# A change to a kernel

A Trainium2 kernel in Tile. Each change is traced through the code before it is run; then its result is given, and at the end why.

## The inputs

From the reference program:

~~~python
D_MODEL = 1024
BATCH = 1
SEQ = 256
DEPTH = 2
N_META = 16
HG_HEADS = 8
HG_DK = 128
HG_DV = D_MODEL // HG_HEADS
HG_DIM_K = HG_HEADS * HG_DK
HG_DIM_V = HG_HEADS * HG_DV
CHUNK = 16
PAD_FRONT = (-N_META) % CHUNK
CONV_DIM = D_MODEL
CONV_WIDTH = 31
D_FF = 2816
N_EXPERTS = 8
TOP_K = 2
D_FF_EXPERT = 3584
N_DENSE = (DEPTH + 1) // 2
N_MOE = DEPTH // 2
DN_ALPHA = (2 * DEPTH) ** 0.25
DN_BETA = (8 * DEPTH) ** -0.25
LN_EPS = 1e-5
RMS_EPS = 1e-6
OFF_Q = 0
OFF_F = OFF_Q + HG_DIM_K
OFF_I = OFF_F + HG_DIM_K
OFF_OG = OFF_I + HG_DIM_V
OFF_CV = OFF_OG + HG_DIM_V
OFF_CG = OFF_CV + CONV_DIM
OFF_GA = OFF_CG + CONV_DIM
OFF_GB = OFF_GA + D_MODEL
IN_COLS = OFF_GB + D_MODEL
kernel_name = "hgrn2_conformer_gated_moe_deepnorm"
~~~

The reference program's inputs, by name, type and shape:

~~~text
x: float32 [1, 256, 1024]
meta_tokens: float32 [16, 1024]
ln_in_g: float32 [1024]
ln_in_b: float32 [1024]
w_in: float32 [2, 1024, 8192]
lower_bounds: float32 [2, 1024]
hg_norm_g: float32 [2, 1024]
w_hg_out: float32 [2, 1024, 1024]
conv_w: float32 [2, 31, 1024]
conv_b: float32 [2, 1024]
conv_ln_g: float32 [2, 1024]
conv_ln_b: float32 [2, 1024]
w_conv_out: float32 [2, 1024, 1024]
w_out: float32 [2, 1024, 1024]
ln1_g: float32 [2, 1024]
ln1_b: float32 [2, 1024]
ffn_w_gate: float32 [1, 1024, 2816]
ffn_w_up: float32 [1, 1024, 2816]
ffn_w_down: float32 [1, 2816, 1024]
moe_router: float32 [1, 1024, 8]
moe_w_gate: float32 [1, 8, 1024, 3584]
moe_w_up: float32 [1, 8, 1024, 3584]
moe_w_down: float32 [1, 8, 3584, 1024]
ln2_g: float32 [2, 1024]
ln2_b: float32 [2, 1024]
~~~

## The kernel

This version passes the check below. Parts that the changes do not touch are left out, as marked.

~~~python
from contextlib import ExitStack
import concourse.bass as bass
import concourse.tile as tile
from concourse import mybir
from concourse.masks import make_identity
F32 = mybir.dt.float32
F32R = mybir.dt.float32r
I32 = mybir.dt.int32
U8 = mybir.dt.uint8
AF = mybir.ActivationFunctionType
ALU = mybir.AluOpType
AX = mybir.AxisListType
PSUM = bass.MemoryType.PSUM
P = 128
D = 1024
KB = D // P
NM = 16
S = 256
T = NM + S
NH = 8
TAPS = 31
PADL = TAPS - 1
FF = 2816
NE = 8
FFE = 3584
ALPHA = 4.0 ** 0.25
LN_EPS = 1e-5
# ... lines 28 to 33 stand in the diff
MID = 3
BP = (2, 3, 3, 4)
ORD = (0, 0), (0, 1), (1, 0)
FIRST = NE - 1
ORDER = [0, 2, 3, 4, 5, 6, 7]
WIDE = [0] * 21 + [1] * 21
G23, GSL, GW = (0, 4), (2, 3), (3, 1)
LATE = 3
CUT = 768
WARM = 22, 4, 11, 14, 13
VECS = ["lower_bounds", "hg_norm_g", "conv_b", "conv_ln_g", "conv_ln_b",
        "ln1_g", "ln1_b", "ln2_g", "ln2_b"]
def f32(ap):
    return ap.bitcast(F32)
class Halves:
    def __init__(self, tiles):
        self.t = tiles
    def blk(self, b, lo=0, hi=None):
        t = self.t[b // 4]
        return t[:, b % 4, lo:t.shape[2] if hi is None else hi]
# ... lines 54 to 65 left out
class Tables:
    LOG, SIG, SILU = "natural_log_exp_and_others", "sigmoid_and_others", "silu_and_others"
    SETS = {AF.Exp: (LOG,), AF.Ln: (LOG,), AF.Sigmoid: (SIG,), AF.Silu: (SILU,), AF.Tanh: (SILU, SIG)}
# ... lines 69 to 75 left out
    def activation(self, out, in_, func, **k):
        self.need(func)
        return self.eng.activation(out, in_, func, **k)
class Trunk:
    def __init__(self, ctx, tc, I, out):
        self.ctx, self.tc, self.nc, self.I, self.out = ctx, tc, tc.nc, I, out
# ... lines 82 to 85 left out
        self.hs = pool("halves", 17)
# ... lines 87 to 90 left out
        self.ps = pool("psum", 3, space=PSUM)
# ... lines 92 to 94 left out
        self.stream, self.fill, self.pend = [], [], []
        self.t_pe = self.t_dve = 0.0
        self.V = Priced(self.nc.vector, self)
        self.A = Tables(self.nc.scalar)
    def name(self, s="t"):
        self.n += 1
        return f"{s}{self.n}"
    def half(self, n, dt=F32, nm="hs", k=4):
        return self.hs.tile([P, k, n], dt, tag="hs", name=self.name(nm))
    def wide(self, n):
        return self.hs.tile([P, 4, n], F32, tag="wide", name=self.name("wide"), bufs=2)
    def halves(self, n, dt=F32, nm="hs"):
        return Halves([self.half(n, dt, nm), self.half(n, dt, nm)])
    def tmp(self, shape, dt=F32):
        return self.tp.tile(shape, dt, tag="tmp", name=self.name("tmp"))
    def mm(self, shape=(P, 512)):
        return self.ps.tile(list(shape), F32, tag="mm", name=self.name("mm"))
    def ca(self, shape=(P, 512)):
        return self.pc.tile(list(shape), F32, tag="ca", name=self.name("ca"))
    def st(self, shape=(P, 512)):
        return self.pst.tile(list(shape), F32, tag="st", name=self.name("st"))
    def warm(self, n):
        ps = self.ca((P, P))
        for _ in range(n):
# ... lines 119 to 121 left out
    def pump(self):
        for _ in range(1 if self.fill else 2):
            if self.stream:
                try:
                    next(self.stream[0])
                except StopIteration:
                    self.stream.pop(0)
        self.t_dve = max(self.t_dve, self.t_pe - 6.0)
        while self.fill and self.t_dve < self.t_pe - 2.0:
            try:
                next(self.fill[0])
            except StopIteration:
                self.fill.pop(0)
    def drain(self):
        while self.stream:
            try:
                next(self.stream[0])
            except StopIteration:
                self.stream.pop(0)
    def finish_fill(self):
        while self.fill:
            try:
                next(self.fill[0])
            except StopIteration:
                self.fill.pop(0)
    def flush(self):
        pend, self.pend = self.pend, []
        for f in pend:
            f()
    def split_half(self, hi, lo, src):
        self.A.activation(hi, src, AF.Copy, scale=0.5)
        self.V.scalar_tensor_tensor(lo, src, 0.5, f32(hi), op0=ALU.mult, op1=ALU.subtract)
    def split(self, hi, lo, src, eng=None):
        self.A.activation(hi, src, AF.Copy)
        (eng or self.V).tensor_tensor(lo, src, f32(hi), op=ALU.subtract)
    def plan(self):
        I = self.I
        u = []
        def piece(w, a, b, c0):
            u.append(w[a:b, c0:c0 + CW].rearrange("(k p) n -> p k n", p=P))
# ... lines 162 to 168 left out
        def layer(l):
            wi = I["w_in"][l]
            mat = {n: (wi, i * D) for i, n in enumerate(["Q", "F", "I", "OG", "CV", "CG", "GA", "GB"])}
            mat["CO"], mat["HO"], mat["WO"] = [(I[n][l], 0) for n in ("w_conv_out", "w_hg_out", "w_out")]
            at = lambda n, j: (mat[n][0], mat[n][1] + j * CW)
# ... lines 174 to 177 left out
            while order:
                if order[0] in (("CG", 0), ("CO", 0)):
                    both(at(*order.pop(0)), at(*order.pop(0)))
# ... lines 181 to 197 left out
    def load_ahead(self, upto):
        while len(self.loaded) < min(upto, len(self.units)):
            src = self.units[len(self.loaded)]
            src = src() if callable(src) else src
            if self.in_hs(len(self.loaded)):
                t = self.hs.tile([P, GR], F32, tag="hs", name=self.name("raw"))
# ... lines 204 to 220 left out
            hi = self.wp.tile([P, GR], F32R, tag="whi", name=self.name("whi"))
            lo = self.wp.tile([P, GR], F32R, tag="wlo", name=self.name("wlo"))
# ... lines 223 to 241 left out
    def take(self, n):
        i = self.used
        self.used += n
        self.prep(self.used)
        return [(hi[:, k, :], lo[:, k, :]) for hi, lo in self.ready[i:i + n] for k in range(hi.shape[1])]
    def gemm(self, x, lo, n, evac, psums=None, start=True, stop=True, kmap=None, kouter=False, before=None):
# ... lines 248 to 251 left out
        ps = psums or [self.mm((P, n)) for _ in range(2)]
        its = [(i, c) for i in range(k) for c in range(2)] if kouter else [(i, c) for c in range(2) for i in range(k)]
        for j, (i, c) in enumerate(its):
# ... lines 255 to 258 left out
            first, last = start and i == 0, stop and i == k - 1
# ... lines 260 to 271 left out
    def gemm_both(self, x, n, evacs, other, before=None):
        nc = self.nc
        ps = [[f((P, n)) for _ in range(2)] for f in (self.mm, other)]
        for i in range(KB):
# ... lines 276 to 280 left out
            for part, y in ORD:
                for u in range(2):
                    for c in range(2):
                        first, last = i == 0 and (part, y) == ORD[0], i == KB - 1 and (part, y) == ORD[2]
# ... lines 285 to 294 left out
    def consts(self):
        nc, cp, I = self.nc, self.cp, self.I
        self.ident = cp.tile([P, P], F32, name="ident")
# ... lines 298 to 306 left out
        nc.gpsimd.iota(a, pattern=[[1, P]], base=0, channel_multiplier=0)
        nc.gpsimd.iota(b, pattern=[[0, P]], base=0, channel_multiplier=1)
# ... lines 309 to 326 left out
    def params(self):
        nc, cp, I = self.nc, self.cp, self.I
        first = self.tmp([2 * KB, P])
        for i, nm in enumerate(("ln_in_g", "ln_in_b")):
            nc.scalar.dma_start(first[i * KB:(i + 1) * KB], I[nm].rearrange("(b p) -> b p", p=P))
        raw = self.hs.tile([P, 5, P], F32, tag="hs", name="params")
# ... lines 333 to 404 left out
        nc, I = self.nc, self.I
# ... lines 406 to 408 left out
            t = self.hs.tile([P, D], F32, tag="hs", name=self.name("xt"))
# ... lines 410 to 417 left out
        (last, _, k), (t0, _, _), (t1, _, _) = self.xt
# ... lines 419 to 425 left out
        self.A.activation(t0, t0, AF.Identity, scale=rs0, bias=nm)
# ... lines 427 to 430 left out
        pt = self.st()
# ... lines 432 to 451 left out
    def norm_sums(self, s, r, first, eng=None):
# ... lines 453 to 472 left out
        self.A.activation(v, v, AF.Ln, bias=self.eps[:, 0:1])
        self.A.activation(rs, v, AF.Exp, scale=-0.5)
# ... lines 475 to 481 left out
    def post_norm(self, r, s, g, b):
# ... lines 483 to 502 left out
        self.A.activation(v, v, AF.Ln, bias=self.eps[:, 0:1])
        self.A.activation(rs, v, AF.Exp, scale=-0.5)
        for i in range(1, ahead):
            shift(i)
        low = []
# ... lines 508 to 525 left out
        self.A.activation(r.blk(i), f32(h[0].blk(i)), AF.Copy, scale=ALPHA)
# ... lines 527 to 529 left out
        self.V.tensor_tensor(x, x, ps, op=ALU.add)
        if b < KB - 1:
            self.norm_sums(s, x, b == 0)
    def conv(self, l, u, ready, s, t0, n, out):
        nc = self.nc
        cw = self.cw[l]
        for j in range(4):
# ... lines 537 to 540 left out
            for tap in range(TAPS):
                for c in range(2):
                    b = 2 * j + c
                    src = u.blk(b, t0 + tap, t0 + tap + n)
# ... lines 545 to 555 left out
        for _ in range(2):
# ... lines 557 to 573 left out
    def forget(self, l, j, f, k):
        def evac(i, ps):
            ff, kk = f[:, (2 * j + i) % 4, :], k[:, (2 * j + i) % 4, :]
            self.A.activation(ff, ps, AF.Sigmoid)
            self.A.activation(kk, ps, AF.Sigmoid, scale=-1.0)
            if l:
                lb, om = self.lb[:, 2 * j + i:2 * j + i + 1], self.omlb[:, 2 * j + i:2 * j + i + 1]
                self.A.activation(ff, ff, AF.Identity, scale=om, bias=lb)
                self.A.activation(kk, kk, AF.Copy, scale=om)
        return evac
    def values(self, i, ps, j):
# ... lines 585 to 588 left out
        def turn():
            pt = self.ca()
            for b in range(2):
                nc.tensor.transpose(pt[:, b * P:(b + 1) * P], self.vals[i][:, b * P:(b + 1) * P], self.ident)
            self.A.activation(self.v[:, :, 2 * j + i, :], pt[:, :S].rearrange("p (b v) -> p b v", b=2), AF.Copy)
            if a == 3:
                self.pend.append(turn_tail)
# ... lines 596 to 600 left out
    def attention(self, hf, f, k, q):
# ... lines 602 to 604 left out
        banks = {}
# ... lines 606 to 609 left out
        def products(h, r=1):
            b = banks[h, r] = []
            p = self.ca()
            n = P - h if h >= 8 else P
            at = 0
            for w in (slice(0, P), slice(P, S)):
                d = p[:n, at:at + 2 * P].rearrange("p (a n) -> p a n", a=4)
                qw = runs(q, w, h, r)
                for i in range(4):
                    nc.tensor.matmul(d[:, i, :], k[:, i, w.start:w.start + n], qw[:, i], start=True, stop=True)
                at += 2 * P
                b.append(d)
                self.t_pe += 0.8
            if h <= 8:
                d = self.ca((P, 2 * NM))[:4 * NM]
                nc.tensor.matmul(d, kt.rearrange("p a t -> p (a t)"), runs(q, slice(S, T), h, r), start=True, stop=True)
                b.append(d.rearrange("p (a n) -> p a n", a=4))
                self.t_pe += 0.2
# ... lines 628 to 642 left out
        def join(h):
            def parts(x):
# ... lines 645 to 649 left out
            last = lambda x: x[:, :, h - 1:h] if h <= 8 else x[:, :, :, h - 1:h]
            (fl, fr), (kl, _), (_, qr) = parts(f), parts(k), parts(q)
            fl, fr = last(fl), last(fr)
# ... lines 653 to 675 left out
        hs = (1, 2, 4, 8, 16, 32, 64)
        even, odd = [lambda x, r=r: x.rearrange("p a (m r) -> p a m r", r=2)[:, :, :, r] for r in range(2)]
        def times(x, y):
            V.tensor_tensor(x, x, y, op=ALU.mult)
# ... lines 680 to 730 left out
    def mixer(self, l, h, before=None, residual=None):
# ... lines 732 to 742 left out
        sg = {}
# ... lines 744 to 827 left out
    def ffn(self, h):
# ... lines 829 to 832 left out
        hid = Halves(gh), Halves(gl)
# ... lines 834 to 867 left out
    def spread_rows(self, *names):
# ... lines 869 to 874 left out
        def part(r, dst):
# ... lines 876 to 881 left out
    def router_weights(self):
# ... lines 883 to 887 left out
        part = cp.tile([P, 2, NE], F32, name="rwp")
# ... lines 889 to 898 left out
        res += [self.hs.tile([P, D], F32, tag="wide", name=self.name("res"), bufs=2) for _ in range(2)]
# ... lines 900 to 908 left out
    def out_proj1(self, mx, res):
        nc = self.nc
        st = self.cp.tile([P, 2, 4, 6], F32, name="st1")
        lt = [self.st((P, NE)) for _ in range(2)]
        self.logit = self.cp.tile([P, 2, NE], F32, name="logit")
        def logits(j):
            pt = self.ca((P, 2, 2, P))
            for i in range(2):
                for tt in range(2):
                    k = 2 * j + i
                    nc.tensor.transpose(pt[:, i, tt, :], res[tt][:, k * P:(k + 1) * P], self.ident)
            t = self.tmp([P, 2, S])
            self.A.activation(t, pt.rearrange("p i t n -> p i (t n)"), AF.Copy)
            def f():
                for i in range(2):
                    k = 2 * j + i
                    for tt in range(2):
                        nc.tensor.matmul(lt[tt], t[:, i, tt * P:(tt + 1) * P], self.rw[:, 0, k, :], start=k == 0, stop=k == KB - 1)
            return f
        late = []
        for j in range(4):
            w = self.take(2)
            ps = [self.mm((P, CW)) for _ in range(2)]
            def products(k, tt):
                a = mx[0].blk(k, tt * P, (tt + 1) * P), mx[1].blk(k, tt * P, (tt + 1) * P)
                nc.tensor.matmul(ps[tt], a[0], w[k][0], start=k == 0, stop=False)
                nc.tensor.matmul(ps[tt], a[0], w[k][1], start=False, stop=False)
                nc.tensor.matmul(ps[tt], a[1], w[k][0], start=False, stop=k == KB - 1)
            if j == 0:
                for k in range(KB):
                    for tt in range(2):
                        products(k, tt)
            for tt in range(2):
                for k in range(KB if j else 0):
                    products(k, tt)
                v = res[tt][:, j * CW:(j + 1) * CW]
                nc.vector.tensor_tensor(v, ps[tt], v, op=ALU.add)
                nc.vector.bn_stats(st[:, tt, j, :], v)
                if tt == 0:
                    self.flush()
                    self.prep(self.used + SPLIT - 2)
                    if j:
                        late.append(logits(j - 1))
                elif late:
                    late.pop()()
# ... lines 954 to 957 left out
        for tt in range(2):
            nc.vector.bn_aggr(mv[:, tt], st[:, tt].rearrange("p c s -> p (c s)"))
        self.A.activation(rs, mv[:, :, 1], AF.Ln, bias=self.eps[:, 0:1])
        self.A.activation(rs, rs, AF.Exp, scale=-0.5)
# ... lines 962 to 965 left out
        w, z = slice(0, CUT), slice(CUT, D)
        def centre(tt, c):
            v.scalar_tensor_tensor(res[tt][:, c], res[tt][:, c], mv[:, tt, 0:1], g[:, c], op0=ALU.subtract, op1=ALU.mult)
        def scale(tt, c):
            v.scalar_tensor_tensor(res[tt][:, c], res[tt][:, c], rs[:, tt:tt + 1], b[:, c], op0=ALU.mult, op1=ALU.add)
# ... lines 971 to 973 left out
        centre(1, slice(0, D))
# ... lines 975 to 977 left out
        nc.gpsimd.tensor_tensor(res[0][:, w], res[0][:, w], b[:, w], op=ALU.add)
        for tt in range(2):
            lg = self.logit[:, tt]
            v.scalar_tensor_tensor(lg, lt[tt], rs[:, tt:tt + 1], self.rsum[:, 1], op0=ALU.mult, op1=ALU.add)
            v.scalar_tensor_tensor(lg, self.rsum[:, 0], nm[:, tt:tt + 1], lg, op0=ALU.mult, op1=ALU.add)
        self.affine = [lambda: scale(1, slice(0, D)), lambda: (centre(0, z), scale(0, z))]
        return res
    def moe_consts(self):
        nc, cp, I = self.nc, self.cp, self.I
        self.iota = cp.tile([P, 2 * P], F32, name="iota")
        nc.gpsimd.iota(self.iota, pattern=[[1, 2 * P]], base=0, channel_multiplier=0, allow_small_or_imprecise_dtypes=True)
        self.fold = cp.tile([P, SLIM], F32, name="fold")
        for i in range(2):
            nc.vector.tensor_copy(self.fold[i * SLIM:(i + 1) * SLIM], self.ident[i * SLIM:(i + 1) * SLIM, i * SLIM:(i + 1) * SLIM])
        self.count_all, self.count_before = [cp.tile([P, P], F32R, name=nm) for nm in ("count_all", "count_before")]
        t = self.tmp([P, P])
# ... lines 994 to 1002 left out
        self.rt = cp.tile([P, KB, NE], F32, name="rt")
        nc.gpsimd.dma_start(self.rt, I["moe_router"][0].rearrange("(k p) e -> p k e", p=P))
    def rank(self, out, x):
        v = self.nc.vector
        n = x.shape[1]
        sh = [P, n, NE, NE]
        gt, eq = self.tmp(sh), self.tmp(sh)
        xj, xe = x[:, :, None, :].to_broadcast(sh), x[:, :, :, None].to_broadcast(sh)
        v.tensor_tensor(eq, xj, xe, op=ALU.is_equal)
        v.tensor_tensor(gt, xj, xe, op=ALU.is_gt)
        v.tensor_tensor(eq, eq, self.tie[:, None].to_broadcast(sh), op=ALU.mult)
        v.tensor_tensor(gt, gt, eq, op=ALU.add)
        v.tensor_reduce(out, gt, axis=AX.X, op=ALU.add)
    def route(self):
        nc, cp = self.nc, self.cp
        v = nc.vector
        small = lambda nm, sh, dt=F32: cp.tile(sh, dt, name=nm)
# ... lines 1020 to 1022 left out
        nt, pp = self.st((P, 1, NE)), self.ca((P, 2, NE))
# ... lines 1024 to 1030 left out
        key, self.key = small("key", [P, 2, NE]), small("keyp", [P, 2, NE])
        v.scalar_tensor_tensor(key, pp, 1.0, f32(sel), op0=ALU.add, op1=ALU.mult)
        v.tensor_scalar(key, key, -1.0, None, op0=ALU.add)
        cnt = small("cnt", [P, 1, NE])
        at = small("at", [P, NE, NE])
        def sorted_by_count(out, x):
            n = x.shape[1]
            t = self.tmp([P, n, NE, NE])
            v.tensor_tensor(t, at[:, None].to_broadcast([P, n, NE, NE]), x[:, :, None, :].to_broadcast([P, n, NE, NE]),
                            op=ALU.mult)
            v.tensor_reduce(out, t, axis=AX.X, op=ALU.add)
        by, er = small("by", [P, 1, NE]), small("er", [P, 1, NE])
        ei, n = small("ei", [P, 2, NE]), small("ein", [P, 2, NE], I32)
        self.index, self.expert, self.count = n[:, 0], {}, n[:, 1]
        def ranks():
            v.tensor_copy(cnt, nt)
            v.tensor_copy(by, cnt)
            v.memset(by[:, :, FIRST:FIRST + 1], 2.0 * S)
            self.rank(er, by)
        def experts():
            v.tensor_tensor(at, er.to_broadcast([P, NE, NE]), self.iota[:, :NE, None].to_broadcast([P, NE, NE]), op=ALU.is_equal)
            sorted_by_count(ei[:, 0:1], self.iota[:, None, :NE])
            sorted_by_count(ei[:, 1:2], cnt)
            v.tensor_copy(n, ei)
        order = [ranks, experts, lambda: sorted_by_count(self.key, key), lambda: self.overflow(ei[:, 1])]
        exps, rest = self.gates(lg, f32(sel), sorted_by_count)
        self.exps, self.late = exps, [*order, rest]
# ... lines 1058 to 1069 stand in the diff
        mx, ex, sm = small("mx", [P, 2]), small("ex", [P, 2, NE]), small("sm", [P, 2])
        self.gate = small("gatep", [P, 2, NE])
        def exps():
            v.tensor_reduce(mx, lg, axis=AX.X, op=ALU.max)
            v.tensor_tensor(ex, lg, mx[:, :, None].to_broadcast([P, 2, NE]), op=ALU.subtract)
            self.A.activation(ex, ex, AF.Exp)
            self.A.need(AF.Silu)
        def rest():
            v.tensor_tensor(ex, ex, sel, op=ALU.mult)
            v.tensor_reduce(sm, ex, axis=AX.X, op=ALU.add)
            v.reciprocal(sm, sm)
            v.tensor_tensor(ex, ex, sm[:, :, None].to_broadcast([P, 2, NE]), op=ALU.mult)
            sorted_by_count(self.gate, ex)
# ... lines 1083 to 1090 left out
    def moe_units(self, seq):
        I = self.I
        def piece(kind, p, g, h):
            e = self.expert_of(p)
            e = bass.ds(e, 1) if p else slice(e, e + 1)
            if kind == "d":
                r = (4 * g + h) * P
                src = I["moe_w_down"][0, e, r:r + P, :]
            else:
                src = I["moe_w_gate" if kind == "g" else "moe_w_up"][0, e, 2 * h * P:(2 * h + 2) * P, g * 512:(g + 1) * 512]
            return src.rearrange("e (k p) n -> p (e k) n", p=P)
        return [lambda a=(kind, p, g, h): piece(*a) for kind, p, g in seq for h in range(4)]
    @staticmethod
    def moe_seq(positions, wide=(), last=None):
        extra = [(kind, 1, g) for g in range(G) for kind in "gud"]
        wide = list(wide)
        seq = []
        for p in positions:
            for g in range(G):
                seq += [("g", p, g), ("u", p, g)]
                if g and (p != last or g < G - LATE):
                    seq.append(("d", p, g - 1))
                for _ in range(wide.pop(0) if wide else 0):
                    seq.append(extra.pop(0))
            seq += [("d", p, g) for g in range(G - 1 if p != last else G - LATE - 1, G)]
        return seq
# ... lines 1117 to 1126 stand in the diff
        n = len(ps)
        per = D // (n * P)
        xs, box = {}, {"left": KB}
        def slice_(k):
            def f():
                if k % per == 0:
                    xs[k // per] = self.hs.tile([P, per, n, P], F32R, tag="hs", name=self.name("xg"))
                oh = box["oh"]
                pt = self.ca((P, n, 2, SLIM))
                for part in range(2):
                    for tt in range(2):
                        nc.tensor.matmul(pt[:, :, part, :], self.parts[part][tt][:, k * P:(k + 1) * P],
                                         oh[:, tt], start=tt == 0, stop=tt == 1)
                dst = xs[k // per][:, k % per].rearrange("p n (a s) -> p n a s", a=2)
                def evac():
                    box["left"] -= 1
                    if k % 2:
                        self.A.activation(dst, pt, AF.Copy)
                    else:
                        nc.vector.tensor_copy(dst, pt)
                self.pend.append(evac)
                if now:
                    self.flush()
            return f
        for i, p in enumerate(ps):
            self.x[p] = [lambda k, i=i: xs[k // per][:, k % per, i, :], box, i]
        todo = [lambda: box.update(oh=self.one_hot(ps, key, SLIM))] + [slice_(k) for k in range(KB)]
# ... lines 1154 to 1156 left out
        else:
            self.tasks += todo
    def gather(self, ps, key, width, now=False, first=None):
        nc = self.nc
        n = len(ps) * width
        per = D // width
        xs, box = {}, {"left": KB}
        def tiles():
            box["oh"] = self.one_hot(ps, key, width)
            for p in ps:
                for part in range(2):
                    for j in range(KB // per):
                        xs[p, part, j] = self.hs.tile([P, per, width], F32R, tag="hs", name=self.name("xg"))
            if first:
                first()
        def slice_(kk, part):
            def f():
                src, oh = self.parts[part], box["oh"]
                pt = self.ca((P, 2, len(ps), width))
                for i in range(2):
                    k = 2 * kk + i
                    for tt in range(2):
                        nc.tensor.matmul(pt[:, i], src[tt][:, k * P:(k + 1) * P], oh[:, tt], start=tt == 0, stop=tt == 1)
                def evac():
                    box["left"] -= 1
                    for i, p in enumerate(ps):
                        dst = xs[p, part, 2 * kk // per][:, 2 * kk % per:2 * kk % per + 2, :]
                        if part:
                            self.A.activation(dst, pt[:, :, i], AF.Copy)
                        else:
                            nc.vector.tensor_copy(dst, pt[:, :, i])
                self.pend.append(evac)
                if now:
                    self.flush()
            return f
        for i, p in enumerate(ps):
            self.x[p] = [[lambda k, part=part, p=p: xs[p, part, k // per][:, k % per, :] for part in range(2)], box, i]
        todo = [tiles] + [slice_(kk, part) for part in range(2) for kk in range(4)]
        if now:
            for f in todo:
# ... lines 1197 to 1268 stand in the diff
        for s, y in zip(self.sum, ys):
            for c in range(2):
                w = s[:, c * 512:(c + 1) * 512]
                if g == 0:
                    self.A.activation(w, y[c], AF.Copy)
                else:
                    self.nc.vector.tensor_tensor(w, w, y[c], op=ALU.add)
# ... lines 1276 to 1316 stand in the diff
            return
        s = self.sg[p]
        def turn():
            pt = self.ca((P, 2, 4, SLIM))
            for j, x in enumerate((s, t)):
                for i in range(4):
# ... lines 1323 to 1329 stand in the diff
                self.hid[p, g] = fs
            self.pend.append(act)
        self.pend2.append(turn)
    def turned(self, oh, i, m, keep=False):
        x = f32(oh[:, :, i])
        box = []
        if oh.shape[3] == SLIM:
            t = self.tmp([P, 2, 2, SLIM])
            self.nc.vector.tensor_copy(t, x[:, :, None, :].to_broadcast([P, 2, 2, SLIM]))
            x = t.rearrange("p t a s -> p t (a s)")
        def turn():
            box.append(self.four(F32R)[:, :m * 2 * P].rearrange("p (m t s) -> p m t s", m=m, t=2) if keep else
                       self.tmp([P, m, 2, P], F32R))
            pt = self.ca((P, m, 2, P))
            for j in range(m):
                for tt in range(2):
                    self.nc.tensor.transpose(pt[:, j, tt, :], x[:, tt, j * P:(j + 1) * P], self.ident)
            self.pend.append(lambda: self.A.activation(box[0], pt, AF.Copy))
        return box, turn
    def turn_ahead(self, p):
        _, box, i = self.x[p]
        self.ot[p], turn = self.turned(box["oh"], i, 1, True)
        self.tasks.append(turn)
    def finish(self, p):
        nc = self.nc
        ys = self.y.pop(p)
        _, box, i = self.x[p]
        oh = box["oh"]
        width = oh.shape[3]
        parts = []
        for y in ys:
            yh, yl = [self.hs.tile([P, D], F32R, tag="hs", name=self.name("ys")) if self.y_hs or len(ys) == 2 else self.four(F32R)
                      for _ in range(2)]
            for c in range(2):
                w = slice(c * 512, (c + 1) * 512)
                self.split(yh[:, w], yl[:, w], y[c])
            parts.append((yh, yl))
        m = len(ys)
        if p in self.ot:
            ot, todo = self.ot.pop(p), []
        else:
            ot, turn = self.turned(oh, i, m)
            todo = [turn]
        def back(tt, c):
            def f():
                w = slice(c * 512, (c + 1) * 512)
                z = self.ca((P, 512))
                k = 0
                for j in range(m):
                    for part in parts[j]:
                        nc.tensor.matmul(z, ot[0][:, j, tt, :], part[:, w], start=k == 0, stop=k == 2 * m - 1)
                        k += 1
                a = self.acc[tt][:, w]
                self.pend.append(lambda: nc.vector.scalar_tensor_tensor(a, z, self.gate[:, tt, p:p + 1], a,
                                                                        op0=ALU.mult, op1=ALU.add))
            return f
        work = todo + [back(tt, c) for tt in range(2) for c in range(2)]
        self.tasks = self.tasks + work if p == 1 else work + self.tasks
    def second(self):
        late, self.pend2 = self.pend2, []
# ... lines 1390 to 1395 stand in the diff
            while self.x[p][1]["left"]:
                if self.pend:
                    self.flush()
                else:
                    self.tasks.pop(0)()
            self.moe_item(kind, p, g, p in wide, p in slim)
            self.second()
            for i in range(4 if n < ahead else 1):
                if self.tasks:
                    if i:
                        self.flush()
                    self.tasks.pop(0)()
                    if n < ahead:
                        self.flush()
        while self.pend or self.pend2 or self.tasks:
            self.flush()
            self.second()
            if self.tasks:
                self.tasks.pop(0)()
    def moe(self, ht):
        nc = self.nc
        self.x, self.y, self.hid, self.sg, self.tasks, self.pend2, self.acc = {}, {}, {}, {}, [], [], ht
        late = []
        self.prep(self.used + SPLIT, late)
        key = self.route()
        slim = range(4, NE)
        seq = self.moe_seq(ORDER, WIDE, ORDER[-1])
        hh, hl = [[self.hs.tile([P, D], F32R, tag="hs", name=self.name("hp")) for _ in range(2)] for _ in range(2)]
        self.A.activation(hh[1], ht[1], AF.Copy)
        w, z = slice(0, CUT), slice(CUT, D)
        def rest():
            self.A.activation(hh[0][:, w], ht[0][:, w], AF.Copy)
            self.affine[1]()
            self.A.activation(hh[0][:, z], ht[0][:, z], AF.Copy)
            low = lambda eng, tt, c: eng.tensor_tensor(hl[tt][:, c], ht[tt][:, c], f32(hh[tt][:, c]), op=ALU.subtract)
            low(nc.vector, 1, slice(0, D))
            low(nc.gpsimd, 0, w)
            low(nc.vector, 0, z)
            self.exps()
            for f in late:
                f()
        self.parts = hh, hl
        self.gather([0], key, CAP, True, rest)
        self.tasks += [lambda tt=tt: self.A.activation(ht[tt], ht[tt], AF.Copy, scale=ALPHA) for tt in range(2)]
        self.ot, self.y_hs = {}, False
        self.units += self.moe_units(seq[21:])
# ... lines 1442 to 1448 stand in the diff
        self.last_stats(ht)
    def moe_rest(self, ht):
        nc = self.nc
        self.sum, self.sg, self.x, self.y = None, {}, {}, {}
# ... lines 1453 to 1468 stand in the diff
                            self.gather_slim([p], key2, now=True)
                            self.moe_run(seq, {}, slim=[p])
            self.A.need(AF.Ln)
            self.last_stats(ht)
        with self.tc.manual_schedule():
            self.last_norm(ht)
    def last_stats(self, r):
        for tt in range(2):
            for c in range(2):
                self.nc.vector.bn_stats(self.stats[:, tt, c], r[tt][:, c * 512:(c + 1) * 512])
    def last_norm(self, r):
        nc, V = self.nc, self.nc.vector
        mv, rs, nm = self.moments
        g, b = self.gb["ln2_g"], self.gb["ln2_b"]
        for tt in range(2):
            V.bn_aggr(mv[:, tt], self.stats[:, tt, 0:2].rearrange("p c s -> p (c s)"))
        self.A.activation(rs, mv[:, :, 1], AF.Ln, bias=self.eps[:, 0:1])
        self.A.activation(rs, rs, AF.Exp, scale=-0.5)
        w, z = slice(0, CUT), slice(CUT, D)
        for tt in range(2):
# ... lines 1489 to 1494 left out
            nc.gpsimd.tensor_tensor(r[tt][:, z], r[tt][:, z], b[:, z], op=ALU.add)
            V.scalar_tensor_tensor(r[tt][:, w], r[tt][:, w], rs[:, tt:tt + 1], b[:, w], op0=ALU.mult, op1=ALU.add)
            nc.sync.dma_start(out[:, w], r[tt][:, w])
            nc.sync.dma_start(out[:, z], r[tt][:, z])
    def setup(self):
        for _ in range(3):
# ... lines 1501 to 1506 left out
        for _ in range(4):
            yield
        total()
    def run(self):
# ... lines 1511 to 1519 left out
        with self.tc.manual_schedule():
# ... lines 1521 to 1533 left out
            def before(i):
                if i + 2 <= KB:
                    block(i + 2)
            self.stream.append(self.setup())
# ... lines 1538 to 1544 left out
        self.mp = self.ctx.enter_context(self.tc.tile_pool(name="moe", bufs=2))
# ... lines 1546 to 1556 left out
def kernel(**inputs):
# ... lines 1558 to 1562 left out
    for name in _INS:
        a = np.ascontiguousarray(inputs[name])
        arrays[f"in_{name}_dram"] = a
        aps[name] = nc.dram_tensor(f"in_{name}_dram", a.shape, mybir.dt.from_np(a.dtype), kind="ExternalInput").ap()
    out = nc.dram_tensor("out_0_dram", (1, S, D), F32, kind="ExternalOutput").ap()
# ... lines 1568 to 1571 left out
~~~

## The check

Each version is built for the chip and then run in the instruction-level simulator with its race detector on. The run must end, and the outputs must be finite and agree with the reference within bounds. A version can fail by a data race, a semaphore race, a deadlock, NaN or inf, wrong values, a read of memory that it has not written, or a refusal by the build. The simulator fills memory that was never written with NaN and refuses most reads of bytes that still belong to an earlier tile. Tile gives a tile its slot at its first write; tiles of one tag take their slots in the order in which the code first writes them, while other ready work may be reordered; a deadlock over slots is found when the kernel is built. The race detector takes semaphore waits and drains, with what follows from them, as order. Queue order serves between TensorE's matmuls and transposes, except in the row-tile case below; on another engine it does not order a compute instruction's write after an earlier compute instruction's read, whatever the distance. It also counts as data races, when nothing orders them, two engines on one PSUM bank and 32-partition quadrant, reads included; two matmuls from different row tiles of one tiling mode into one bank and quadrant; and two Pool instructions in which different Q7 cores both read or both write the same 16 partitions, the cores being counted from each operand's start partition. A wait on an engine's compute instruction covers its earlier compute instructions. Most reads of SBUF or PSUM bytes last written under another tensor's name are refused, padding included.

## Change 1, to the kernel above

~~~diff
--- before.py
+++ after.py
@@ -28,6 +28,7 @@
 RMS_EPS = 1e-6
 G = FFE // 512
 CW, CAP, SLIM, GR = 256, 128, 64, 1024
+FULL, SECOND = CAP + SLIM, "second"
 RAW, SPLIT, DENSE = 6, 6, 244
 AHEAD, EXTRA, END = DENSE + 6, 6, 340
 PIECES = DENSE + 8 * 12 * G
@@ -1058,12 +1059,12 @@
         return key[:, :, FIRST:FIRST + 1]
     def overflow(self, count):
         v = self.nc.vector
-        t = self.tmp([P, 3])
+        t = self.tmp([P, 4])
         self.over = self.cp.tile([P, 1], I32, name="over")
-        for j, (p, cap) in enumerate(((0, CAP), (2, CAP), (4, SLIM))):
+        for j, (p, cap) in enumerate(((0, CAP), (1, FULL), (2, CAP), (4, SLIM))):
             v.tensor_scalar(t[:, j:j + 1], count[:, p:p + 1], -float(cap), 0.0, op0=ALU.add, op1=ALU.max)
-        v.tensor_tensor(t[:, 0:1], t[:, 0:1], t[:, 1:2], op=ALU.add)
-        v.tensor_tensor(self.over, t[:, 0:1], t[:, 2:3], op=ALU.add)
+        v.tensor_tensor(t[:, 0:2], t[:, 0:2], t[:, 2:4], op=ALU.add)
+        v.tensor_tensor(self.over, t[:, 0:1], t[:, 1:2], op=ALU.add)
     def gates(self, lg, sel, sorted_by_count):
         nc, v = self.nc, self.nc.vector
         small = lambda nm, sh: self.cp.tile(sh, F32, name=nm)
@@ -1117,10 +1118,12 @@
     def one_hot(self, ps, key, width):
         n = len(ps)
         oh = self.mp.tile([P, 2, n, width], F32R, tag="oh", name=self.name("oh"), bufs=3)
-        sh = [P, n, width]
+        parts = [(0, FULL, 0), (FULL, width, CAP)] if width > CAP else [(0, width, 0)]
         for tt in range(2):
-            self.nc.vector.tensor_tensor(oh[:, tt], self.iota[:, None, :width].to_broadcast(sh),
-                                         key[:, tt, ps[0]:ps[-1] + 1, None].to_broadcast(sh), op=ALU.is_equal)
+            for a, b, c in parts:
+                sh = [P, n, b - a]
+                self.nc.vector.tensor_tensor(oh[:, tt, :, a:b], self.iota[:, None, c:c + b - a].to_broadcast(sh),
+                                             key[:, tt, ps[0]:ps[-1] + 1, None].to_broadcast(sh), op=ALU.is_equal)
         return oh
     def gather_slim(self, ps, key, now=False):
         nc = self.nc
@@ -1197,72 +1200,94 @@
                 f()
         else:
             self.tasks += todo
+    def gather_lanes(self, p, key):
+        nc = self.nc
+        xs, box = {}, {"left": KB}
+        def tiles():
+            box["oh"] = self.one_hot([p], key, 2 * CAP)
+            for part in (0, 1, SECOND):
+                xs[part] = self.hs.tile([P, KB, P], F32R, tag="hs", name=self.name("xg"))
+        def slice_(kk, part):
+            def f():
+                src, oh = self.parts[part], box["oh"]
+                pt = self.ca((P, 2, 2 * CAP))
+                for i in range(2):
+                    k = 2 * kk + i
+                    for tt in range(2):
+                        nc.tensor.matmul(pt[:, i], src[tt][:, k * P:(k + 1) * P], oh[:, tt, 0], start=tt == 0, stop=tt == 1)
+                def evac():
+                    box["left"] -= 1
+                    b = slice(2 * kk, 2 * kk + 2)
+                    a = slice(part * SLIM, (part + 1) * SLIM)
+                    for dst, v in ((xs[part][:, b], pt[:, :, :CAP]), (xs[SECOND][:, b, a], pt[:, :, CAP:FULL])):
+                        if part:
+                            self.A.activation(dst, v, AF.Copy)
+                        else:
+                            nc.vector.tensor_copy(dst, v)
+                self.pend.append(evac)
+            return f
+        self.x[p] = [[lambda k, part=part: xs[part][:, k, :] for part in range(2)], box, 0]
+        self.x[SECOND] = [lambda k: xs[SECOND][:, k, :], box, 0]
+        self.tasks += [tiles] + [slice_(kk, part) for part in range(2) for kk in range(4)]
     def moe_item(self, kind, p, g, wide, slim):
         nc = self.nc
+        lanes = [(p, False), (SECOND, True)] if wide else [(p, slim)]
         if kind == "d" and wide:
             self.y[p] = [[self.ca((P, 512)) for _ in range(2)], [self.mm((P, 512)) for _ in range(2)]]
         elif kind == "d" and g == 0:
             self.y[p] = [[self.st((P, 512)) for _ in range(2)]]
-        while kind == "d" and (p, g) not in self.hid:
+        while kind == "d" and any((q, g) not in self.hid for q, _ in lanes):
             self.flush()
             self.second()
         if kind != "d":
-            x = self.x[p][0]
-            banks = [self.mm((P, 512)) for _ in range(2 if wide else 1)]
-        if kind == "d":
-            f = self.hid.pop((p, g))
+            banks = [self.mm((P, 512)) for _ in lanes]
+        else:
+            hid = [self.hid.pop((q, g)) for q, _ in lanes]
         near = kind == "d" and p != NE - 1 and g == G - 2 and not wide
         for h in range(4):
-            w = self.take(1)
+            (whi, wlo), *more = self.take(1)
             if kind == "d":
-                whi, wlo = w[0]
-                for j, y in enumerate(self.y[p]):
-                    for c in range(2):
-                        cc = slice(c * 512, (c + 1) * 512)
-                        if slim:
-                            nc.tensor.matmul(y[c], f[:, h], whi[:, cc], start=h + g == 0, stop=False)
-                            nc.tensor.matmul(y[c], f[:, h], wlo[:, cc], start=False, stop=h == 3 and g == G - 1)
-                            continue
-                        a, b = [x[:, h, j * P:(j + 1) * P] for x in f]
-                        first, last = h == 0 and (wide or g == 0), h == 3 and (wide or g == G - 1)
-                        nc.tensor.matmul(y[c], a, whi[:, cc], start=first, stop=False)
-                        nc.tensor.matmul(y[c], a, wlo[:, cc], start=False, stop=False)
-                        nc.tensor.matmul(y[c], b, whi[:, cc], start=False, stop=last)
+                first, last = h == 0 and (wide or g == 0), h == 3 and (wide or g == G - 1)
+                for c in range(2):
+                    cc = slice(c * 512, (c + 1) * 512)
+                    high, low = [], []
+                    for (_, thin), y, f in zip(lanes, self.y[p], hid):
+                        high += [(y[c], f[:, h])] if thin else [(y[c], f[0][:, h]), (y[c], f[1][:, h])]
+                        low += [(y[c], f[:, h] if thin else f[0][:, h])]
+                    self.products(high, low, whi[:, cc], wlo[:, cc], first, last)
             else:
-                for j in range(4 if wide else 1):
-                    for i, (whi, wlo) in enumerate(w):
-                        first, last = h == 0 and i == 0, h == 3 and i == 1
-                        if slim:
-                            nc.tensor.matmul(banks[0], x(2 * h + i), whi, start=first, stop=False)
-                            nc.tensor.matmul(banks[0], x(2 * h + i), wlo, start=False, stop=last)
-                            continue
-                        a, b = x[0](2 * h + i), x[1](2 * h + i)
-                        if wide:
-                            dst = banks[j // 2][:, (j % 2) * CW:(j % 2 + 1) * CW]
-                            cc = slice(j * P, (j + 1) * P)
-                            first = first and j % 2 == 0
-                            nc.tensor.matmul(dst, whi[:, cc], a, start=first, stop=False, skip_group_check=True)
-                            nc.tensor.matmul(dst, whi[:, cc], b, start=False, stop=False, skip_group_check=True)
-                            nc.tensor.matmul(dst, wlo[:, cc], a, start=False, stop=last, skip_group_check=True)
-                        else:
-                            nc.tensor.matmul(banks[0], a, whi, start=first, stop=False)
-                            nc.tensor.matmul(banks[0], b, whi, start=False, stop=False)
-                            nc.tensor.matmul(banks[0], a, wlo, start=False, stop=last)
+                for i, (whi, wlo) in enumerate([(whi, wlo), *more]):
+                    high, low = [], []
+                    for (q, thin), d in zip(lanes, banks):
+                        x, k = self.x[q][0], 2 * h + i
+                        high += [(d, x(k))] if thin else [(d, x[0](k)), (d, x[1](k))]
+                        low += [(d, x(k) if thin else x[0](k))]
+                    self.products(high, low, whi, wlo, h == 0 and i == 0, h == 3 and i == 1)
             if h in ((0, 2) if near else (1,)):
                 self.flush()
             if near and h == 1:
                 self.second()
             self.prep(self.used + SPLIT - 1)
-        if slim and kind != "d":
-            self.pend.append(lambda: self.fold_parts(kind, p, g, banks[0]))
-        elif kind == "g":
-            self.pend.append(lambda: self.silu(p, g, banks))
-        elif kind == "u":
-            self.pend.append(lambda: self.times(p, g, banks, wide))
-        elif wide:
-            self.pend.append(lambda: self.gain(p, g, self.y[p]))
-        elif g == G - 1:
-            self.pend.append(lambda: self.finish(p))
+        if kind == "d":
+            if wide:
+                self.pend.append(lambda: self.gain(p, g, self.y[p]))
+            elif g == G - 1:
+                self.pend.append(lambda: self.finish(p))
+            return
+        for (q, thin), d in zip(lanes, banks):
+            if thin:
+                self.pend.append(lambda q=q, d=d: self.fold_parts(kind, q, g, d))
+            elif kind == "g":
+                self.pend.append(lambda q=q, d=d: self.silu(q, g, d))
+            else:
+                self.pend.append(lambda q=q, d=d: self.times(q, g, d))
+    def products(self, high, low, whi, wlo, first, last):
+        seen = []
+        for d, x in high:
+            self.nc.tensor.matmul(d, x, whi, start=first and not any(d is e for e in seen), stop=False)
+            seen.append(d)
+        for d, x in low:
+            self.nc.tensor.matmul(d, x, wlo, start=False, stop=last)
     def gain(self, p, g, ys):
         if g == 0:
             self.sum = [self.four(F32) for _ in ys]
@@ -1276,41 +1301,38 @@
         if g == G - 1:
             self.y[p] = [[s[:, c * 512:(c + 1) * 512] for c in range(2)] for s in self.sum]
             self.finish(p)
-    def silu(self, p, g, banks):
-        t = self.four(F32) if len(banks) == 2 else self.tmp([P, 512])
-        for i, b in enumerate(banks):
-            self.A.activation(t[:, i * 512:(i + 1) * 512], b, AF.Silu)
+    def silu(self, p, g, bank):
+        t = self.lane_tmp(p)
+        self.A.activation(t, bank, AF.Silu)
         self.sg[p] = t
+    def lane_tmp(self, p):
+        if p == SECOND:
+            t, self.shared = self.shared, None
+            return t[:, 512:]
+        if not (p == 1 and self.lanes):
+            return self.tmp([P, 512])
+        self.shared = self.four(F32)
+        return self.shared[:, :512]
     def four(self, dt):
         return self.mp.tile([P, D], dt, tag="four", name=self.name("four"), bufs=6)
-    def times(self, p, g, banks, wide):
-        nc = self.nc
-        if wide:
-            f = self.four(F32)
-            for i, b in enumerate(banks):
-                nc.vector.tensor_tensor(f[:, i * 512:(i + 1) * 512], self.sg[p][:, i * 512:(i + 1) * 512], b, op=ALU.mult)
-            fh, fl = [self.hs.tile([P, 4, CW], F32R, tag="hs", name=self.name("fw")) for _ in range(2)]
+    def times(self, p, g, bank):
+        nc = self.nc
+        f = self.lane_tmp(p)
+        nc.vector.tensor_tensor(f, self.sg[p], bank, op=ALU.mult)
+        fs = self.hs.tile([P, 2, 4, P], F32R, tag="hs", name=self.name("fs"))
+        fh, fl = fs[:, 0], fs[:, 1]
+        def turn():
+            pt = self.ca((P, 4, P))
+            for i in range(4):
+                nc.tensor.transpose(pt[:, i, :], f[:, i * P:(i + 1) * P], self.ident)
             def split():
-                self.split(fh, fl, f.rearrange("p (b n) -> p b n", b=4))
+                self.split(fh, fl, pt)
                 self.hid[p, g] = fh, fl
-            self.pend2.append(split)
-        else:
-            f = self.tmp([P, 512])
-            nc.vector.tensor_tensor(f, self.sg[p], banks[0], op=ALU.mult)
-            fs = self.hs.tile([P, 2, 4, P], F32R, tag="hs", name=self.name("fs"))
-            fh, fl = fs[:, 0], fs[:, 1]
-            def turn():
-                pt = self.ca((P, 4, P))
-                for i in range(4):
-                    nc.tensor.transpose(pt[:, i, :], f[:, i * P:(i + 1) * P], self.ident)
-                def split():
-                    self.split(fh, fl, pt)
-                    self.hid[p, g] = fh, fl
-                self.pend.append(split)
-            self.pend2.append(turn)
+            self.pend.append(split)
+        self.pend2.append(turn)
     def fold_parts(self, kind, p, g, bank):
         nc = self.nc
-        t = self.tmp([P, 512])
+        t = self.lane_tmp(p)
         self.A.activation(t, bank, AF.Copy)
         if kind == "g":
             self.sg[p] = t
@@ -1323,7 +1345,7 @@
                     nc.tensor.matmul(pt[:, j, i, :], x[:, i * P:(i + 1) * P], self.fold, start=True, stop=True)
             def act():
                 a, f = self.tmp([P, 4, SLIM]), self.tmp([P, 4, SLIM])
-                fs = self.tmp([P, 4, P], F32R)
+                fs = self.hs.tile([P, 4, P], F32R, tag="hs", name=self.name("fs")) if p == SECOND else self.tmp([P, 4, P], F32R)
                 self.A.activation(a, pt[:, 0], AF.Silu)
                 nc.vector.tensor_tensor(f, a, pt[:, 1], op=ALU.mult)
                 self.split(fs[:, :, :SLIM], fs[:, :, SLIM:], f)
@@ -1390,6 +1412,7 @@
         for f in late:
             f()
     def moe_run(self, seq, start, ahead=0, wide=(), slim=()):
+        self.lanes = bool(wide)
         for n, (kind, p, g) in enumerate(seq):
             if kind == "g" and (p, g) in start:
                 start[p, g]()
@@ -1442,7 +1465,7 @@
         self.tasks += self.late
         self.moe_run(seq, {G23: lambda: self.gather([2, 3], self.key, CAP),
                            GSL: lambda: self.gather_slim(slim, self.key),
-                           GW: lambda: self.gather([1], self.key, 2 * CAP),
+                           GW: lambda: self.gather_lanes(1, self.key),
                            (7, 1): lambda: self.spread_rows("ln2_g", "ln2_b"),
                            (7, 4): lambda: self.turn_ahead(7)}, 2, [1], slim)
         self.A.need(AF.Ln)
@@ -1453,16 +1476,16 @@
         over = nc.values_load(self.over[0:1, 0:1], min_val=0, max_val=S)
         with self.tc.If(over > 0):
             key2 = self.cp.tile([P, 2, NE], F32, name="key2")
-            for ps, cap in (((0,), CAP), ((2, 3), CAP), ((4, 5, 6, 7), SLIM)):
+            for ps, cap in (((0,), CAP), ((1,), FULL), ((2, 3), CAP), ((4, 5, 6, 7), SLIM)):
                 nc.vector.tensor_scalar(key2, self.key, -float(cap), None, op0=ALU.add)
                 with ExitStack() as inner:
                     for p in ps:
-                        self.y_hs = p > 2
+                        self.y_hs = p not in (0, 2)
                         n = nc.values_load(self.count[0:1, p:p + 1], min_val=0, max_val=S)
                         inner.enter_context(self.tc.If(n > cap))
                         seq = self.moe_seq([p])
                         self.units += self.moe_units(seq)
-                        if cap == CAP:
+                        if cap >= CAP:
                             self.gather([p], key2, CAP, now=True)
                             self.moe_run(seq, {})
                         else:
~~~

### Trace

1. Hunks in order.
- Constants: `FULL` = 192 and `SECOND` = "second".
- `overflow`: `t` grows to four columns, with a test of position 1 against 192.
- `one_hot`: at width 256 the columns are compared in two pieces.
- `gather_lanes` (new): three "hs" tiles, one "ca" bank per slice, an "oh" tile.
- `moe_item` and `products`: the wide path becomes two token-major lanes; the "mm" and "ca" banks for `y` stay.
- `silu`, `lane_tmp`, `times`, `fold_parts`: lanes share one "four" tile; hidden values go to "hs".
- `moe_run`: sets `self.lanes`. The start table calls `gather_lanes`.
- `moe_rest`: the group `((1,), FULL)`, a new `y_hs` rule, `cap >= CAP`.

2. `overflow`. The loop fills j = 0..3 with positions 0, 1, 2, 4 against 128, 192, 128, 64. `t[:, 0:2] + t[:, 2:4]` writes exactly its first input, then columns 0 and 1 are added into `over`. All four columns are written before they are read. There are 512 selections in all, so positive excesses over these caps stay below 256. Positions 1 on are sorted by count, so position 1 bounds its own lane. Closed.

3. `one_hot` at width 256. `parts` = [(0,192,0), (192,256,128)]. The first piece compares iota 0..191 with columns 0..191; the second compares iota 128..191 with columns 192..255. `self.iota` has 256 columns, all written in `moe_consts`. With n = 1, `oh[:, tt, :, a:b]` is [P,1,192] and then [P,1,64], matching `sh`. Every column is written. Widths 128 and 64 take one piece as before.

4. `gather_lanes`. The trip kk=0, part=0 writes `pt` (P,2,256), which is 2 KiB, one bank. For i=0 the two matmuls accumulate; for i=1 `start=True` clears the bank's bits. Does that lose i=0? By the Trainium skill's PSUM page, `first_mm` clears bits and not data, and i=0 has finished accumulating. Closed.
The evacuation copies columns 0..127 to `xs[part]`, and 128..191 to `xs[SECOND][:, b, 0:64]` for part 0 or `64:128` for part 1. Over kk=0..3 and both parts all 8 blocks and 128 columns are written. `left` starts at 8 and drops once per evacuation: 4 × 2 = 8. The loop on `self.x[p][1]["left"]` ends exactly when SECOND is whole too. Each `pt` is read by one engine only, so no two engines share that bank in reading.

5. Gate and up, wide, h=0. `lanes` = [(1,False),("second",True)], two "mm" banks. Unit w has two k rows, so `more` holds one pair; a "d" unit has one k row, so `more` is empty.
`high` = [(d0,hi),(d0,lo),(d1,both)]. `start` is true for the first d0, false for the second, true for d1, by `d is e`. The low products are one per bank, and `stop=last` falls on them. Shapes: x [P,128] stationary, w [P,512] moving, output [128,512], one bank. At h=3, i=1 k is 7. For a slim position the list has one entry, hi then lo as before.

6. Lane temporaries. Can SECOND take `shared` when it is None? For "g" the pends go in order `silu(1)`, `fold_parts(SECOND)`; for "u" `times(1)`, `fold_parts(SECOND)`. They are adjacent in `pend`, and `flush` runs them in that order. `lane_tmp(1)` sets `shared` just before SECOND reads it. The halves 0..511 and 512..1023 are disjoint, each written whole before use. `self.lanes` is True throughout the main run, whose tail drains `pend` and `pend2`. In `moe_rest` `wide` is empty, so position 1 uses `tmp`. The lambdas bind q and d by default arguments, so the loop variables do not leak. Closed.

7. Down, wide. `hid[1,g]` = (`fs[:,0]`, `fs[:,1]`), each [P,4,128]; `hid[SECOND,g]` = [P,4,128], hi in 64 columns and lo in 64. The loop waits until both keys exist. `zip` pairs lane 1 with the two "ca" banks and SECOND with the two "mm" banks. `first` is true at h=0, and the `is` test finds the same `y[c]` object, so only its first product starts.
SECOND yields rows 0..63 = hi·W and 64..127 = lo·W. In `finish` the columns 128..255 of `oh` become the second transposed block, whose rows 64..127 repeat 0..63. The return product therefore adds both halves. Values agree.

8. Slots of "four" (6). The worst stretch found is around finish(4): 2 for `sum`, 2 for yh/yl, 1 shared gate, 1 shared up. That is 6, since the extras cycle g,u,d one per group and the previous pair is released after its turns. At (5,0) the up tile is written in the flush of item g(5,1); the four `back` tasks finish by u(5,1); no seventh tile comes before that. `finish(1)` has two ys, so it takes "hs". No cycle.

9. "hs" falls from 4 to 3 gather tiles, and the hidden pair stays at 2 (`fs` and SECOND's `fs`). Sizes are at most 4 KiB, the size already used. The "tmp" tag gains SECOND's a and f, live only within `act`; its pool depth is in left-out lines. A slim position's own `act` holds a, f and its fs in "tmp" as well, so the new demand is no greater there.

10. "ca" after an up item: the two turns (one bank each) and one task's bank are written before the next flush. "mm" has 3, and the depth of the "ca" pool is left out. If it is short, TensorE waits for `split` or `act`, which run on ScalarE and VectorE and need only earlier products. Before d(1,0) a slim turn, a task and two y banks may overlap; the act that frees one waits only on its own `pt`, not on y. No cycle shows.

11. Reads of one bank by two engines: `split` reads `pt` on ScalarE, then VectorE reads `pt` and `hi`. The second needs the first's output, so it is ordered. The fold's `act` has Silu on ScalarE before the VectorE product that reads `a`. Closed.

12. `moe_rest`, position 1: key2 = key − 192, and a gather of width 128 covers the at most 64 left. `wide` is False, so `y[1]` uses "st"; `y_hs` True gives yh/yl from "hs", the route position 3 took. `finish` appends its work to an empty queue, and the tail drains it. Closed.

13. No fault was found on the printed lines. The riskiest new access is SECOND's read of `xs[SECOND]`, filled by two engines in halves; `while self.x[p][1]["left"]` with the shared `box` closes it. What remains open is slot depth in pools whose sizes are left out. The forecast is a pass.

Verdict before the run: it passes the check (chance of passing: 80 in 100).

### Result

The version passed the check.

## Why change 1 passed

A near version deadlocked:

~~~text
DeadlockException: Deadlock detected!
Tile four4385_21223 (needed by I-20043, BassTileConditionalBlock from kernel.py::1477) is waiting for a slot of tag 'four' of pool 'moe' (bufs=6); only 2 of that tag's slots are held (by four3794_19069, four3795_19071), but this control-flow block can't start until as many are free as its body uses.
If the tiles on a line above must be live at the same time, raise bufs= for their tag or give some of them another tag.
  line 1591, in kernel: with tile.TileContext(nc) as tc:
~~~

From that version to this one:

~~~diff
--- before.py
+++ after.py
@@ -1481,5 +1481,5 @@
                 with ExitStack() as inner:
                     for p in ps:
-                        self.y_hs = p > 2
+                        self.y_hs = p not in (0, 2)
                         n = nc.values_load(self.count[0:1, p:p + 1], min_val=0, max_val=S)
                         inner.enter_context(self.tc.If(n > cap))
~~~

The place that could most easily have broken is the `four` tag around the overflow `If`, not the lanes themselves. In `finish` a single-lane result takes yh and yl from `self.four(F32R)` unless `self.y_hs` is true. Inside the `If`, `wide` is empty, so `lane_tmp` uses `tmp` and `gain` is not called; that choice is the body's only printed source of `four` tiles.

The change adds position 1 to the loop. With `p not in (0, 2)`, positions 0 and 2 take 2 tiles each: 4 of `bufs=6`. The near version's `p > 2` also makes position 1 take 2, so 6.

The message states the deciding rule: a control-flow block cannot start until as many slots are free as its body uses. It reports 2 held, which leaves 4 free: enough for 4, not for 6. It names the conditional block as the waiter, and the differing line alone moves position 1's pair between `four` and `hs`.

The holders' names are consecutive, but the message does not name their lines. For a deadlock they must stay held until after the `If`. The two rows of `spread_rows("ln2_g", "ln2_b")`, which `last_norm` reads later, would fit, though the lines that allocate them are left out; yh and yl of `finish(7)` would not, since they are last read before the `If`. The near version's deadlock is found in the build, so nothing reaches a chip.

The trace in hindsight. Step 12 met the deciding line: "`y_hs` True gives yh/yl from "hs"". It closed the place without adding up what the whole `If` body draws from `four`, 4 tiles against 6 slots with 2 held, so the risk was touched but not weighed. Step 8 counted `four` only in the main run, and step 13 named `xs[SECOND]` as the riskiest access instead.

Recounts agree: 4 to 3 gather tiles, 8 evacuations, excess below 256. Steps 9 and 10 rested on left-out pool depths; step 8's claim about when the `back` tasks finish was not fully traced. The pass settles those slot doubts for the build and simulator.

To carry over. When a change adds an iteration inside a Tile `If`, then for each tag of which other tiles may still hold slots when the block starts, add up the tiles over the whole body and compare them with `bufs` minus those held slots.
